# A change to a kernel

A Trainium2 kernel in Tile. Each change is traced through the code before it is run; then its result is given, and at the end why.

## The inputs

From the reference program:

~~~python
D_MODEL = 1024
BATCH = 1
SEQ = 1024
DEPTH = 2
N_MIXERS = 2
HEAD_DIM = 64
N_HEADS = D_MODEL // HEAD_DIM
Q_BLOCK = 128
CONV_WIDTH = 31
CONV_INNER = D_MODEL
FFN_DIM = 2816
FFN_CONV_WIDTH = 3
EPS = 1e-6
N_A = (DEPTH + 1) // 2
N_B = DEPTH // 2
kernel_name = "fox_conformer_convffn_hybrid"
_drawn_inputs = setup_inputs
def setup_inputs(seed: int = 0) -> dict:
    key = jax.random.key(seed)
    ks = iter(jax.random.split(key, 32))
    D, H, C, F = D_MODEL, N_HEADS, CONV_INNER, FFN_DIM
    out_scale = (2 * DEPTH) ** -0.5
    def nrm(shape, scale):
        return jax.random.normal(next(ks), shape, jnp.float32) * scale
    def gain(shape):
        return 1.0 + nrm(shape, 0.02)
    x = jax.random.normal(next(ks), (BATCH, SEQ, D), jnp.float32)
    fg_base = jnp.linspace(0.0, 4.0, H, dtype=jnp.float32)
    return {
        "x": x,
        "fox_norm_g": gain((N_A, D)),
        "fox_w_in": nrm((N_A, D, 3 * D + H), D ** -0.5),
        "fox_b_f": fg_base[None, :] + nrm((N_A, H), 0.1),
        "fox_q_g": gain((N_A, H, HEAD_DIM)),
        "fox_k_g": gain((N_A, H, HEAD_DIM)),
        "fox_w_o": nrm((N_A, D, D), D ** -0.5 * out_scale),
        "conv_norm_g": gain((N_B, D)),
        "conv_w_pw1": nrm((N_B, D, 2 * C), D ** -0.5),
        "conv_b_pw1": nrm((N_B, 2 * C), 0.02),
        "conv_w_dw": nrm((N_B, CONV_WIDTH, C), CONV_WIDTH ** -0.5),
        "conv_b_dw": nrm((N_B, C), 0.02),
        "conv_ln_g": gain((N_B, C)),
        "conv_w_pw2": nrm((N_B, C, D), C ** -0.5 * out_scale),
        "conv_b_pw2": nrm((N_B, D), 0.02),
        "ffn_norm_g": gain((DEPTH, D)),
        "ffn_w_up": nrm((DEPTH, D, 2 * F), D ** -0.5),
        "ffn_w_dw": nrm((DEPTH, FFN_CONV_WIDTH, 2 * F), FFN_CONV_WIDTH ** -0.5),
        "ffn_b_dw": nrm((DEPTH, 2 * F), 0.02),
        "ffn_w_down": nrm((DEPTH, F, D), F ** -0.5 * out_scale),
    }
def setup_inputs(seed=0):
    import zlib
    import numpy as np
    out = dict(_drawn_inputs(seed))
    spreads = {}
    factors = {'fox_norm_g': 7.938,
     'fox_q_g': 8.0,
     'fox_k_g': 8.0,
     'conv_norm_g': 42.18,
     'conv_b_pw1': 40.837,
     'conv_b_dw': 38.148,
     'conv_ln_g': 62.578,
     'conv_b_pw2': 22.042,
     'ffn_norm_g': 4.776,
     'ffn_b_dw': 5.086}
    for name, (base, spread) in spreads.items():
        noise = np.random.default_rng([zlib.crc32(name.encode()), seed]).standard_normal(out[name].shape)
        drawn = base * np.exp(spread * noise) if base else spread * noise
        out[name] = __import__('jax').numpy.asarray(drawn.astype(out[name].dtype))
    for name, factor in factors.items():
        out[name] = (out[name] * factor).astype(out[name].dtype)
    return out
~~~

## The kernel

This version passes the check below. Parts that the changes do not touch are left out, as marked.

~~~python
import itertools
from collections import deque
from contextlib import ExitStack
import concourse.bass as bass
import concourse.tile as tile
from concourse import mybir
from concourse.masks import make_identity
F32 = mybir.dt.float32
F32R = mybir.dt.float32r
BF16 = mybir.dt.bfloat16
AF = mybir.ActivationFunctionType
ALU = mybir.AluOpType
PSUM = bass.MemoryType.PSUM
DRAM = bass.MemoryType.DRAM
P = 128
D = 1024
S = 1024
NH = 16
HD = 64
KT = D // P
NB = S // P
F = 2816
NF = F // P
EPS = 1e-6
def f32(ap):
    return ap.bitcast(F32)
def even(pool, cols, **kw):
    return pool.tile([P, (cols + 63) // 64 * 64], F32, **kw)[:, :cols]
X_BUFS = 6
NC_BUFS = 2
KV_BUFS = 22
WIN_BUFS = 5
WO_POOL = 3
RAW_BUFS = 8
SPLIT_BUFS = 8
# ... lines 36 to 57 stand in the diff
            return
        hi, lo = (t.wp.tile(self.shape, F32R, tag=m, name=t.n(m), bufs=SPLIT_BUFS) for m in ("whi", "wlo"))
        t.nc.scalar.copy(hi, raw)
        t.nc.sync.dma_start(f32(lo), self.lo)
        self.parts = hi, lo
class Half:
    def __init__(self, quarters):
        self.q = quarters
    def at(self, k):
        return self.q[k // 4][:, k % 4, :]
class Trunk:
    def __init__(self, ctx, tc):
        self.tc = tc
        self.nc = tc.nc
        self.ctx = ctx
        self.cp = ctx.enter_context(tc.tile_pool(name="consts", bufs=1, reuse_waits="tile"))
        self.hp = ctx.enter_context(tc.tile_pool(name="ht", bufs=8, reuse_waits="tile"))
        self.mhalf = self.cp.tile([P, 32], F32, name="mhalf")
        self.ident = self.cp.tile([P, P], F32, name="ident")
        make_identity(self.nc, self.ident)
        self.nc.gpsimd.memset(self.mhalf, -0.5)
        self.uid = 0
        self.scales, self.turns = [], []
        self.ahead = []
        self.stores = []
        self.region = None
    def n(self, s):
        self.uid += 1
        return f"{s}_{self.uid}"
    def rows_to_cols(self, pool, psum, tag, dst, rows):
        nc = self.nc
        tot = sum(r.shape[0] for r in rows)
        t = pool.tile([P, P], F32, tag="rows", name=self.n("rows"), bufs=1)
# ... lines 91 to 94 left out
        ps = psum.tile([P, 512], F32, tag=tag, name=self.n("rowsps"))
        nc.tensor.transpose(ps[:, :tot], t[:tot, :], self.ident[:tot, :tot])
        nc.vector.tensor_copy(dst, ps[:, :tot])
    def quarter(self, name, dtype=F32R, late=False):
        pool = self.lp if late else self.hp
        return pool.tile([P, 4, 512], dtype, tag="q", name=self.n(name))
    def ht_half(self, h):
        return tuple(Half([self.quarter(f"{m}{h}") for _ in range(2)]) for m in ("hthi", "htlo"))
    def new_ht(self):
        return [self.ht_half(h) for h in range(2)]
    def rms_rstd(self, pool, ss, n, width):
# ... lines 106 to 123 stand in the diff
            for q in range(KT // 4):
                ps = psum.tile([P, 4, P], F32, tag=tag, name=self.n("nps"))
                for j in range(4):
                    k = 4 * q + j
                    nc.tensor.transpose(ps[:, j, :], t["hn"][:, k * P : (k + 1) * P], self.ident)
                out(q, c, ps)
        if behind is None:
            scale()
            turn()
        else:
            self.scales.append(scale)
            self.turns.append(turn)
    def norms(self, scales, turns):
        def run():
            for _ in range(turns):
                self.turns.pop(0)()
            for _ in range(scales):
                self.scales.pop(0)()
        return Piece(run)
    def store(self, dst, src):
        self.stores.append([2, lambda: self.nc.sync.dma_start(dst, src)])
    def order(self, *engines):
        def run():
            if self.region is not None:
                self.region.__exit__(None, None, None)
            self.region = self.tc.manual_schedule(engines=set(engines) if engines else None)
            self.region.__enter__()
        return Piece(run)
    def trace(self, pieces):
        loaded, ready = deque(), deque()
        raws = 0
        def split():
            nonlocal raws
            p = loaded.popleft()
            while sum(r.tiles for r in ready) + p.tiles > READY + 1:
                run()
            if p.split:
                p.split()
            raws -= p.freed
            ready.append(p)
        def run():
            p = ready.popleft()
            p.run()
            if p.tiles:
                for w in self.stores:
                    w[0] -= 1
                while self.stores and self.stores[0][0] <= 0:
                    self.stores.pop(0)[1]()
# ... lines 172 to 185 left out
    def to_split(self, gain, ht):
        nc = self.nc
        hi, lo = ht
        def out(q, c, ps):
            for j in range(4):
                k = 4 * q + j
                nc.scalar.activation(hi.at(k)[:, c], ps[:, j, :], AF.Copy, scale=gain[:, k : k + 1])
            for j in range(4):
                k = 4 * q + j
                nc.vector.scalar_tensor_tensor(
                    lo.at(k)[:, c], ps[:, j, :], gain[:, k : k + 1], f32(hi.at(k)[:, c]),
# ... lines 197 to 202 stand in the diff
            for j in range(4):
                g = gain[:, 4 * q + j : 4 * q + j + 1]
                if j % 2 == 0:
                    nc.scalar.activation(quarters[q][:, j, c], ps[:, j, :], AF.Copy, scale=g)
                else:
                    nc.vector.tensor_scalar(quarters[q][:, j, c], ps[:, j, :], g, None, op0=ALU.mult)
        return out
    def split(self, hi, lo, raw, vector=False):
        self.nc.scalar.copy(hi, raw)
        (self.nc.vector if vector else self.nc.gpsimd).tensor_tensor(lo, raw, f32(hi), op=ALU.subtract)
    def mm3(self, out, lh, ll, rh, rl, start, stop, more=False):
# ... lines 214 to 217 left out
    def ffn_tables(self, pool, psum, tag, l, w_dw, b_dw):
        tab = even(self.cp, 8 * NF, name=f"ffntab{l}").rearrange("p (a t) -> p a t", a=4)
        for a in range(2):
            rows = []
            for j in (2 * a, 2 * a + 1):
                src = w_dw[l, j] if j < 3 else b_dw[l]
# ... lines 224 to 228 left out
    def load(self, src, shape):
        raw = self.wp.tile(shape, F32, tag="raw", name=self.n("raw"), bufs=RAW_BUFS)
        self.nc.sync.dma_start(raw, src)
        return raw
    def halves(self, raw, shape, vector=False):
        hi = self.wp.tile(shape, F32R, tag="whi", name=self.n("whi"), bufs=SPLIT_BUFS)
        lo = self.wp.tile(shape, F32R, tag="wlo", name=self.n("wlo"), bufs=SPLIT_BUFS)
        self.split(hi, lo, raw, vector)
        return hi, lo
    def split_ahead(self, src, lo):
        nc = self.nc
        shape = list(lo.shape)
        t = {}
        def load():
            t["raw"] = self.wp.tile(shape, F32R, tag="raw", name=self.n("araw"), bufs=RAW_BUFS)
            nc.sync.dma_start(f32(t["raw"]), src)
        def split():
            raw = t["raw"]
            hi = self.wp.tile(shape, F32R, tag="whi", name=self.n("ahi"), bufs=SPLIT_BUFS)
            nc.scalar.copy(hi, f32(raw))
            nc.vector.tensor_tensor(raw, f32(raw), f32(hi), op=ALU.subtract)
            nc.sync.dma_start(lo, f32(raw))
        return Piece(lambda: None, load, split, 1)
    def part(self, m):
        return self.pp.tile([P, 512], F32, tag="part", name=self.n(m), bufs=PART_BUFS)
    def down(self, xs, h, nh, lhs, rows, after=None, los=None):
        nc = self.nc
        m = slice(nh * 512, (nh + 1) * 512)
        pss = []
        def piece(j):
            w = Weight(self, rows[j][:, m], [P, 512], los.get((nh, j)) if los else None)
            a = lhs(j, w)
            both = [x for x in (a, w) if isinstance(x, Weight)]
            def run():
                if j == 0:
                    pss.extend(self.bank("dn") for _ in range(4))
                hi, lo = a.parts if isinstance(a, Weight) else a()
                for b in range(4):
# ... lines 267 to 273 stand in the diff
                tb = 4 * h + b
                nc.vector.tensor_tensor(xs[tb][:, m], xs[tb][:, m], pss[b], op=ALU.add)
                if after is not None:
                    after(tb)
        for j in range(len(rows)):
            yield piece(j)
        yield Piece(add)
    def combine(self, made, keep):
# ... lines 282 to 314 left out
        for begin in (sums, last):
            for i in range(6):
                def run(i=i, begin=begin):
                    if i >= 2:
                        low(i - 2)
                    if 1 <= i < 5:
                        high(i - 1)
                    if i < 4:
                        begin(i)
# ... lines 324 to 329 left out
        return self.pup.tile([P, 512], F32, tag="up", name=self.n(m))
    def early(self, l, keep, w_up):
# ... lines 332 to 334 left out
        def piece(f, j, dst):
            w = Weight(self, wu[:, 4 * j : 4 * j + 4, f * P : (f + 1) * P], [P, 4, P], vector=keep["vector"])
            def run():
                if j == 0:
                    banks[f] = self.bank("e11")
                self.product(banks[f], w, *(m.q[j] for m in keep["ht0"]), j == 0)
                t = self.part("ev")
                nc.scalar.copy(t, banks[f])
                self.store(dst[f], t)
            return Piece(run, w.load, w.split, 1, tiles=1)
        begun, f = keep["begun"], 0
        while begun or (f < NF and not keep["stop"]):
            if f < NF and not keep["stop"] and not keep["hold"]:
                begun.append(f)
                f += 1
                yield piece(f - 1, 0, keep["p1d"])
# ... lines 351 to 357 stand in the diff
        def pair(f):
            fts = (f, NF + f)
            st = {}
            ready = f < keep["done"]
            def loads():
                for a, ft in (("a1", f), ("a2", NF + f)):
                    for j in range(2):
                        st[a + "12"[j]] = self.load(wu[:, 4 * j : 4 * j + 4, ft * P : (ft + 1) * P], shape)
            def total(o, x, y, op):
                st[o] = st[x] if o == "s4" else self.part(o)
                nc.gpsimd.tensor_tensor(st[o], *(st[m].rearrange("p a b -> p (a b)") if m[0] == "a" else st[m]
                                                 for m in ((y, x) if o == "s4" else (x, y))), op=op)
            def fetch(m, src):
                st[m] = self.part(m)
                nc.sync.dma_start(st[m], src[f])
            def taps(s, h, ps):
# ... lines 374 to 380 left out
                else:
                    e = st["e", s]
                    for o, i, j in ((0, 0, 0), (0, 1, 1), (1, 1, 0)):
                        o = acc[:, o : o + 1]
                        nc.scalar.activation(o, e[:, i : i + 1], AF.Identity, bias=o, scale=tap[j])
                for j in (1, 2):
                    nc.vector.scalar_tensor_tensor(
                        acc[:, j:], ps[:, : 512 - j], tap[2 - j], acc[:, j:], op0=ALU.mult, op1=ALU.add
                    )
                if s == 0:
                    nc.scalar.activation(acc, acc, AF.Silu)
                st[s, h] = acc
# ... lines 393 to 399 stand in the diff
                behind = kw.pop("behind", None)
                def split():
                    if sums:
                        sums()
                    w.split()
                    if behind:
                        behind()
                def run():
                    first = ps not in st
                    if first:
                        st[ps] = self.bank(ps)
                    self.product(st[ps], w, *fac[right], first)
                    after()
# ... lines 413 to 447 left out
            out = {
                6: piece("s2", "t2", "y", p6, sums=s12, behind=s4, freed=3 if ready else 2),
                5: piece("s1", "t1", "z", p5), 7: piece("s3", "t3", "y", p7),
                4: piece("a22", "t4", "y", p4, freed=1), 3: piece("s4", "b22", "z", p3),
            }
            if ready:
                out[6].load, out[6].raws = loads, 4
            else:
                out[1] = piece("a11", "b11", "x", p1, freed=0)
                out[1].load, out[1].raws = loads, 4
                out[2] = piece("a12", "b21", "x", lambda: taps(0, 0, st["x"]), freed=1)
            return out
# ... lines 460 to 485 stand in the diff
    def attn(self, wst0, x_in, gain, w_in, b_f, q_g, k_g, extra=lambda *a: None, early=lambda: None):
        nc, tc = self.nc, self.tc
        W = 3 * P + NH
        with ExitStack() as st:
            xp = st.enter_context(tc.tile_pool(name="ax", bufs=X_BUFS, reuse_waits="tile"))
            sp = st.enter_context(tc.tile_pool(name="asm", bufs=2, reuse_waits="tile"))
            cp = st.enter_context(tc.tile_pool(name="ac", bufs=1, reuse_waits="tile"))
            small = wst0.enter_context(tc.tile_pool(name="aend", side="right", bufs=1, reuse_waits="tile")).tile(
                [P, 56], F32, name="asmall"
            )
            kp = self.kp = wst0.enter_context(tc.tile_pool(name="akv", side="right", bufs=KV_BUFS, reuse_waits="tile"))
            wst = ExitStack()
            wp = wst.enter_context(tc.tile_pool(name="aw", side="right", bufs=2, reuse_waits="tile"))
            dr = self.ctx.enter_context(tc.tile_pool(name="adram", bufs=1, space=DRAM))
            pj = st.enter_context(tc.tile_pool(name="ppj", bufs=2, space=PSUM, reuse_waits="tile"))
            pss = st.enter_context(tc.tile_pool(name="pss", bufs=2, space=PSUM, reuse_waits="tile"))
            ptr = st.enter_context(tc.tile_pool(name="ptr", bufs=3, space=PSUM, reuse_waits="tile"))
            pov = st.enter_context(tc.tile_pool(name="pov", bufs=1, space=PSUM, reuse_waits="tile"))
# ... lines 504 to 506 left out
            def load_w(p, q):
                wid = W if p == 0 else 3 * P
                hi, lo, raw = (
                    wp.tile([P, 2 * W + 32], dt, tag=m, name=self.n(m), bufs=n)[:, : 2 * wid].rearrange(
# ... lines 511 to 524 left out
            def load_x(t):
                xt = xp.tile([P, D], F32, tag="nct", name=self.n("xin"), bufs=NC_BUFS)
                nc.sync.dma_start(xt, x_in[t * P : (t + 1) * P, :])
                return xt
            first = [load_x(0)]
            gains = small[:, : 3 * KT]
# ... lines 531 to 535 left out
            gain = gains[:, :KT]
# ... lines 537 to 558 left out
            ht = self.new_ht()
            def load_norm(t):
                xt = first[t] if t < 2 else load_x(t)
# ... lines 562 to 569 left out
            def project(p, ws, t):
# ... lines 571 to 576 left out
                ps = pj.tile([P, 512], F32, tag="pj", name=self.n("pj"))
# ... lines 578 to 593 left out
                ss = sp.tile([P, 4], F32, tag="ss4", name=self.n("ss4"), bufs=8)
# ... lines 595 to 622 left out
            def cum():
# ... lines 624 to 635 left out
                ps = [pss.tile([P, 512], F32, tag="s", name=self.n("cum_ps"))[:, : NB * NH] for _ in range(2)]
# ... lines 637 to 650 left out
            def softmax_rows(p, h, g, nct):
                ds = pairs[p]
                prow = {}
                for i in (2 * g, 2 * g + 1):
# ... lines 655 to 658 left out
                    for bank in range(g // 2 + 1):
                        ps = pss.tile([P, 512], F32, tag="s", name=self.n("s"))
# ... lines 661 to 727 left out
            def attn_units(p):
                st = {}
                def first(g, h):
                    if h not in st:
                        nct = xp.tile([P, S], F32, tag="nct", name=self.n("nct"), bufs=NC_BUFS)
                        nc.sync.dma_start(nct, ncd[2 * p + h : 2 * p + h + 1, :].partition_broadcast(P))
                        st[h] = nct
                    st[g, h] = softmax_rows(p, h, g, st[h])
# ... lines 736 to 744 left out
            late = []
            def fetch(hf, k0, k1):
                if hf not in ot:
                    ot[hf] = self.ht_half(hf)
                for q in range(2):
                    j0, j1 = max(k0, 4 * q), min(k1, 4 * q + 4)
                    for a in range(2 if j0 < j1 else 0):
                        nc.sync.dma_start(
                            f32(ot[hf][a].q[q][:, j0 - 4 * q : j1 - 4 * q, :]),
                            otd[a][j0:j1, :, hf * 512 : (hf + 1) * 512].rearrange("k p s -> p k s"),
                        )
# ... lines 756 to 789 left out
    def wo_load(self, raws, w_o, k, pool=None, vector=False):
        raw = raws.tile([P, D], F32, tag="raw", name=self.n("raw"), bufs=3)
# ... lines 792 to 805 left out
    def attn_out(self, x_in, xs, ot, ws, after):
        nc, tc = self.nc, self.tc
        with ExitStack() as st:
            dp = st.enter_context(tc.tile_pool(name="wops", bufs=2, space=PSUM, reuse_waits="tile"))
            for tb in range(NB):
# ... lines 811 to 814 left out
                for nh in range(2):
                    m = slice(nh * 512, (nh + 1) * 512)
                    ps = dp.tile([P, 512], F32, tag="wo", name=self.n("wops"))
# ... lines 818 to 825 left out
    def conv_tables(self, pool, psum, tag, b_pw1, w_dw, b_dw, ln_g):
# ... lines 827 to 830 left out
        rows = w_dw.rearrange("j (t p) -> (j t) p", p=P)
# ... lines 832 to 842 left out
    def conv(self, xs, xd, h, ht, w_pw1, los, taps, vec, w_pw2, halo, after):
# ... lines 844 to 851 left out
        def glu(ct):
            pss = [None, None]
            def piece(s, q):
                c0 = s * D + ct * P
                w = Weight(self, wv[:, 4 * q : 4 * q + 4, c0 : c0 + P], [P, 4, P], los[2 * ct + s][q])
                def run():
                    if q == 0:
                        pss[s] = self.bank("pw1")
                    lh, ll = w.parts
                    hhi, hlo = ht[h]
                    for j in range(4):
                        k = 4 * q + j
                        self.mm3(pss[s], lh[:, j, :], ll[:, j, :], hhi.at(k), hlo.at(k), k == 0, k == KT - 1)
                return Piece(run, w.load, w.split, 1, tiles=1)
            def gate():
                sg = self.part("sg")
                nc.scalar.activation(sg, pss[1], AF.Sigmoid, bias=vec[:, 1, ct : ct + 1])
                u = self.up_.tile([P, H + 512], F32, tag="u", name=self.n("u"), bufs=2)
                nc.scalar.copy(u[:, 0:H], halo[:, ct, :])
                nc.vector.scalar_tensor_tensor(
                    u[:, H:], pss[0], vec[:, 0, ct : ct + 1], sg, op0=ALU.add, op1=ALU.mult
                )
                if h == 0:
                    nc.scalar.copy(halo[:, ct, :], u[:, 512:])
                us[ct] = u
# ... lines 877 to 883 stand in the diff
            tap = lambda j: taps[:, j, ct : ct + 1]
            def some(i0, i1):
                if i0 == 0:
                    t["u"] = us.pop(ct)
                    t["acc"] = self.pst.tile([P, 512], F32, tag="t", name=self.n("cacc"))
                    t["pacc"] = self.part("pacc")
                    t["done"] = 0
                u, acc, pacc = t["u"], t["acc"], t["pacc"]
                win = lambda j: u[:, j : j + 512]
                if i0 == 0:
                    nc.scalar.activation(pacc, win(0), AF.Identity, bias=vec[:, 2, ct : ct + 1], scale=tap(0))
                for i in range(i0, i1):
                    j = n_pool + i
                    if i == 0:
                        nc.vector.tensor_scalar(acc, win(j), tap(j), None, op0=ALU.mult)
                    else:
                        nc.vector.scalar_tensor_tensor(acc, win(j), tap(j), acc, op0=ALU.mult, op1=ALU.add)
                    while t["done"] < min(n_pool - 1, (n_pool - 1) * (i + 1) // (nv - 2)):
                        t["done"] += 1
                        p = self.part("prod")
                        nc.scalar.activation(p, win(t["done"]), AF.Copy, scale=tap(t["done"]))
                        nc.gpsimd.tensor_tensor(pacc, pacc, p, op=ALU.add)
            def end():
                if ct == 0:
                    st["yq"] = [self.quarter("y", F32, late=True) for _ in range(2)]
                    st["sqa"] = self.part("sqa")
# ... lines 910 to 919 stand in the diff
            else:
# ... lines 921 to 935 stand in the diff
            def squares():
                ss = self.pst.tile([P, 512], F32, tag="t", name=self.n("ssps"))
                for b in range(4):
                    nc.tensor.matmul(
                        ss[:, b : b + 1], st["sqa"][:, b * P : (b + 1) * P], ones[:, 0:1], start=True, stop=True
                    )
                r = st["r"] = self.up_.tile([P, 4], F32, tag="r", name=self.n("r"), bufs=1)
                nc.vector.tensor_copy(r, ss[:, 0:4])
                self.rms_rstd(None, r, D, 4)
                dg = st["dg"] = self.part("dg")
# ... lines 946 to 962 left out
            for ct in range(0, KT + 2, 2):
                def some(ct=ct):
                    for c in (ct, ct + 1):
                        if c < KT:
                            scale(c)
                    for c in (ct - 2, ct - 1):
                        if c >= 0:
                            low(c)
                yield Piece(some)
        def rest():
            for nh in range(2):
                for p in self.down(
                    xs, h, nh, lambda k, w: lambda: (st["z"][0].at(k), st["z"][1].at(k)),
                    [w_pw2[k * P : (k + 1) * P, :] for k in range(KT)], after if nh == 1 else None,
                ):
                    yield p
# ... lines 979 to 1000 stand in the diff
    T = Trunk(ctx, tc)
    tabs = []
    gtab = even(T.cp, 3 * KT, name="gtab")
    gains = [gtab[:, i * KT : (i + 1) * KT] for i in range(3)]
    def tables(pool, psum, tag):
        vs = (a["ffn_norm_g"][0], a["conv_norm_g"][0], a["ffn_norm_g"][1])
        T.rows_to_cols(pool, psum, tag, gtab, [v.rearrange("(t p) -> t p", p=P) for v in vs])
        for l in range(2):
            tabs.append(T.ffn_tables(pool, psum, tag, l, a["ffn_w_dw"], a["ffn_b_dw"]))
        tabs.append(
# ... lines 1011 to 1014 left out
    def early():
        pool = wst.enter_context(tc.tile_pool(name="woa", side="right", bufs=1, reuse_waits="tile"))
        wop.append(pool)
        wo.extend(T.wo_load(pool, a["fox_w_o"][0], k, pool) for k in range(WO_POOL))
        wo.extend(T.wo_load(pool, a["fox_w_o"][0], k) for k in range(WO_POOL, 6))
    ot = T.attn(wst, a["x"][0], a["fox_norm_g"][0], a["fox_w_in"][0], a["fox_b_f"][0], a["fox_q_g"][0],
                     a["fox_k_g"][0], tables, early)
    taps, vec = tabs[2]
    T.lp = ctx.enter_context(tc.tile_pool(name="late", bufs=6, reuse_waits="tile"))
    T.scr = ctx.enter_context(tc.tile_pool(name="scr", bufs=1, reuse_waits="tile"))
    dram = ctx.enter_context(tc.tile_pool(name="xdram", bufs=1, space=DRAM))
# ... lines 1026 to 1032 stand in the diff
    def normer(gain, keep, late=False):
        def after(tb):
            if tb == 0:
# ... lines 1036 to 1046 stand in the diff
            p = next(gen, STOP)
            if p is STOP:
                return False
            yield p
        return True
    def both(a, b, n, m):
        while (yield from some(a, n)):
            yield from some(b, m)
    def turned(gen, n=1):
# ... lines 1056 to 1058 left out
        yield from some(gen, n)
        yield T.norms(1, 1)
        yield from some(gen, 2 * n)
        yield T.norms(0, 1)
        yield from some(gen, n)
        yield T.norms(0, 1)
    w_up = a["ffn_w_up"]
    def begin(l, keep):
        keep.update(
            done=0, begun=[], hold=False, stop=False, vector=False, p1d=[dram.tile([P, 512], F32, name=f"p1d{l}_{f}") for f in range(NF)],
# ... lines 1069 to 1093 stand in the diff
    keep = {"xd": xds[0]}
    T.attn_out(a["x"][0], xs, ot, wo, normer(gains[0], keep))
# ... lines 1096 to 1101 stand in the diff
    halo = even(T.cs, KT * (a["conv_w_dw"].shape[1] - 1), name="halo").rearrange("p (k e) -> p k e", k=KT)
    nc.gpsimd.memset(halo, 0.0)
    T.ones = T.cs.tile([P, P], F32, name="ones")
    nc.gpsimd.memset(T.ones, 1.0)
    w_pw1 = a["conv_w_pw1"][0]
    pwlo = [[dram.tile([P, 4, P], F32, name=f"pwlo{i}_{q}") for q in range(2)] for i in range(2 * KT)]
    dnlo = {}
    for ct in range(KT):
        for s in range(2):
            for q in range(2):
# ... lines 1112 to 1119 stand in the diff
                return T.split_ahead(src, dnlo[i])
            T.ahead.append(make)
    keep1 = {"xd": xds[2]}
# ... lines 1123 to 1171 stand in the diff
        while keep1["begun"]:
# ... lines 1173 to 1178 stand in the diff
        yield from ffn_up(1, keep1, first, downs[0], True)
        for d in downs:
            yield from d
    T.trace(pieces())
_INS = ["x", "fox_norm_g", "fox_w_in", "fox_b_f", "fox_q_g", "fox_k_g", "fox_w_o", "conv_norm_g", "conv_w_pw1",
        "conv_b_pw1", "conv_w_dw", "conv_b_dw", "conv_ln_g", "conv_w_pw2", "conv_b_pw2", "ffn_norm_g", "ffn_w_up",
        "ffn_w_dw", "ffn_b_dw", "ffn_w_down"]
_OUT = (1, S, D)
# ... lines 1187 to 1201 left out
~~~

## The check

Each version is built for the chip and then run in the instruction-level simulator with its race detector on. The run must end, and the outputs must be finite and agree with the reference within bounds. A version can fail by a data race, a semaphore race, a deadlock, NaN or inf, wrong values, a read of memory that it has not written, or a refusal by the build. The simulator fills memory that was never written with NaN and refuses most reads of bytes that still belong to an earlier tile. Tile gives a tile its slot at its first write; tiles of one tag take their slots in the order in which the code first writes them, while other ready work may be reordered; a deadlock over slots is found when the kernel is built.

## Change 1, to the kernel above

~~~diff
--- before.py
+++ after.py
@@ -36,22 +36,31 @@
 PART_BUFS = 14
 HN_BUFS = 2
 N_POOL = 10
-CONV_DOWN = (4, 1)
-CONV_FILL = (6, 1)
+BEAT = 3.6
 LAG = 3
 READY = 5
 AHEAD = 5
+ORDERED = 10
 class Piece:
-    def __init__(self, run, load=None, split=None, raws=0, freed=None, tiles=0):
-        self.run, self.load, self.split = run, load, split
+    def __init__(self, run, load=None, split=None, raws=0, freed=None, tiles=0, vector=0):
+        self.run, self.load, self.split, self.vector = run, load, split, vector
         self.raws, self.freed, self.tiles = raws, raws if freed is None else freed, tiles
 class Weight:
-    def __init__(self, t, src, shape, lo=None, vector=False):
-        self.t, self.src, self.shape, self.lo, self.vector = t, src, shape, lo, vector
+    def __init__(self, t, src, shape, lo=None, vector=False, hi=None):
+        self.t, self.src, self.shape, self.lo, self.vector, self.hi = t, src, shape, lo, vector, hi
+        self.raws = 0 if hi is not None else 1
     def load(self):
-        self.raw = self.t.load(self.src, self.shape)
+        if self.raws:
+            self.raw = self.t.load(self.src, self.shape)
     def split(self):
         t = self.t
+        if not self.raws:
+            self.parts = tuple(
+                t.wp.tile(self.shape, F32R, tag=m, name=t.n(m), bufs=SPLIT_BUFS) for m in ("whi", "wlo")
+            )
+            for part, src in zip(self.parts, (self.hi, self.lo)):
+                t.nc.sync.dma_start(f32(part), src)
+            return
         raw = self.src() if callable(self.src) else self.raw
         if self.lo is None:
             self.parts = t.halves(raw, self.shape, self.vector)
@@ -106,18 +115,22 @@
         nc = self.nc
         nc.gpsimd.tensor_scalar(ss, ss, 1.0 / n, EPS, op0=ALU.mult, op1=ALU.add)
         nc.gpsimd.tensor_tensor(ss, ss, self.mhalf[:, :width], op=ALU.pow)
-    def norm_block(self, scr, psum, tag, xt, out, tb, stag="scr", behind=None):
+    def norm_block(self, scr, psum, tag, xt, out, tb, stag="scr", behind=None, gains=None):
         nc = self.nc
         c = slice((tb % 4) * P, (tb % 4 + 1) * P)
         t = {}
         def scale():
             ss = scr.tile([P, 1], F32, tag="ss", name=self.n("ss"), bufs=8)
             hn = t["hn"] = scr.tile(
-                [P, D], F32, tag=stag, name=self.n("hn"), **({} if stag != "scr" else {"bufs": HN_BUFS})
+                [P, D], F32, tag=stag, name=self.n("hn"), **({} if stag == "x" else {"bufs": HN_BUFS})
             )
             nc.scalar.activation(hn, xt, AF.Square, accum_out=ss)
             self.rms_rstd(scr, ss, D, 1)
-            nc.vector.tensor_scalar(hn, xt, ss[:, 0:1], None, op0=ALU.mult)
+            if gains is None:
+                nc.vector.tensor_scalar(hn, xt, ss[:, 0:1], None, op0=ALU.mult)
+            for i, g in enumerate(gains or ()):
+                m = slice(i * 512, (i + 1) * 512)
+                nc.vector.scalar_tensor_tensor(hn[:, m], xt[:, m], ss[:, 0:1], g, op0=ALU.mult, op1=ALU.mult)
             if behind is not None:
                 behind()
         def turn():
@@ -197,6 +210,17 @@
                     op0=ALU.mult, op1=ALU.subtract,
                 )
         return out
+    def to_split_as_is(self, ht):
+        nc = self.nc
+        def out(q, c, ps):
+            hi, lo = (m.q[q][:, :, c] for m in ht)
+            nc.scalar.copy(hi, ps)
+            nc.vector.tensor_tensor(lo, ps, f32(hi), op=ALU.subtract)
+        return out
+    def to_whole_as_is(self, quarters):
+        nc = self.nc
+        copies = (nc.scalar.copy, nc.vector.tensor_copy)
+        return lambda q, c, ps: copies[q](quarters[q][:, :, c], ps)
     def to_whole(self, gain, quarters):
         nc = self.nc
         def out(q, c, ps):
@@ -267,7 +291,8 @@
                     c = slice(b * P, (b + 1) * P)
                     self.mm3(pss[b], hi[:, c], lo[:, c], *w.parts, j == 0, j == len(rows) - 1)
             return Piece(
-                run, lambda: [x.load() for x in both], lambda: [x.split() for x in both], len(both), tiles=len(both)
+                run, lambda: [x.load() for x in both], lambda: [x.split() for x in both], sum(x.raws for x in both),
+                tiles=len(both), vector=sum(x.vector for x in both),
             )
         def add():
             for b in range(4):
@@ -351,7 +376,7 @@
             if len(begun) > 2 or keep["stop"] or keep["hold"] or f == NF:
                 keep["done"] += 1
                 yield piece(begun.pop(0), 1, keep["c11d"])
-    def up(self, l, fac, w_up, tab, actd, keep):
+    def up(self, l, fac, w_up, tab, actd, keep, actlo=None):
         nc = self.nc
         wu = w_up[l].rearrange("(k p) f -> p k f", p=P)
         shape = [P, 4, P]
@@ -393,7 +418,14 @@
             def gated(h):
                 a, b = st.pop((0, h)), st.pop((1, h))
                 nc.vector.tensor_tensor(b, a, b, op=ALU.mult)
-                self.store(actd[f][:, h * 512 : (h + 1) * 512], b)
+                if h == 0 or actlo is None or ready:
+                    self.store(actd[f][:, h * 512 : (h + 1) * 512], b)
+                    return
+                hi, lo = (self.pp.tile([P, 512], F32R, tag="part", name=self.n(m), bufs=PART_BUFS) for m in ("ah", "al"))
+                self.split(hi, lo, b, True)
+                actlo[f] = self.dram.tile([P, 512], F32, name=f"actlo{f}")
+                self.store(actd[f][:, 512:], f32(hi))
+                self.store(actlo[f], f32(lo))
             def piece(left, right, ps, after, **kw):
                 w = Weight(self, lambda: st[left] if left[0] == "a" else st[left].rearrange("p (a b) -> p a b", a=4), shape)
                 sums = kw.pop("sums", None)
@@ -460,26 +492,22 @@
         before = {}
         for f in range(NF):
             now = pair(f)
-            for i in (1, 6):
-                if i in now:
-                    yield now[i]
-            for i in (4, 3):
-                if before:
-                    yield before[i]
-            for i in (2, 5, 7):
-                if i in now:
-                    yield now[i]
-            if 1 in now:
-                for _ in range(min(AHEAD, len(self.ahead))):
+            for n, p in enumerate(now.get(i) if i not in (4, 3) else before.get(i) for i in (1, 6, 4, 3, 2, 5, 7)):
+                if p:
+                    yield p
+                if 1 in now and n >= 7 - AHEAD and self.ahead:
                     yield self.ahead.pop(0)()
             before = now
         yield STOP
         yield before[4]
         yield STOP
         yield before[3]
-    def down_acts(self, xs, l, h, actd, w_down, after, los=None):
+    def down_acts(self, xs, l, h, actd, w_down, after, los=None, actlo=None):
         def act(f, w):
-            return Weight(self, actd[f][:, h * 512 : (h + 1) * 512], [P, 512], vector=w.lo is None)
+            src = actd[f][:, h * 512 : (h + 1) * 512]
+            if actlo and f in actlo:
+                return Weight(self, None, [P, 512], actlo[f], hi=src)
+            return Weight(self, src, [P, 512], vector=w.lo is None)
         rows = [w_down[l, f * P : (f + 1) * P, :] for f in range(NF)]
         for nh in range(2):
             yield from self.down(xs, h, nh, act, rows, after if nh == 1 else None, los)
@@ -877,7 +905,7 @@
             for s in range(2):
                 for q in range(2):
                     yield piece(s, q)
-            yield Piece(gate)
+            yield Piece(gate, vector=1)
         def taps_of(ct):
             nv = C - n_pool
             t = {}
@@ -910,10 +938,10 @@
                 y = ys[ct] = st["yq"][ct // 4][:, ct % 4, :]
                 nc.vector.tensor_tensor(y, t["acc"], t["pacc"], op=ALU.add)
             for i in range(0, nv, 3):
-                yield Piece(lambda i=i: some(i, min(i + 3, nv)))
+                yield Piece(lambda i=i: some(i, min(i + 3, nv)), vector=min(3, nv - i))
                 if i == 6 and ct > 0:
                     yield Piece(lambda: square(ct - 1))
-            yield Piece(end)
+            yield Piece(end, vector=1)
         def square(ct):
             if ct == 0:
                 nc.scalar.activation(st["sqa"], ys[ct], AF.Square)
@@ -921,15 +949,26 @@
                 sq = self.part("sq")
                 nc.scalar.activation(sq, ys[ct], AF.Square)
                 nc.gpsimd.tensor_tensor(st["sqa"], st["sqa"], sq, op=ALU.add)
-        def first():
+        def first(fill):
+            beat = 0
             yield from glu(0)
-            if h == 1:
-                yield from glu(1)
             for ct in range(KT):
-                if ct + 1 < KT and (h, ct) != (1, 0):
-                    yield from alternate(taps_of(ct), glu(ct + 1), 1)
-                else:
-                    yield from taps_of(ct)
+                gates = glu(ct + 1) if ct + 1 < KT else iter(())
+                turn = 0
+                for t in taps_of(ct):
+                    while beat > 0:
+                        p = None
+                        for g in ([gates] + fill)[:: -1 if turn else 1]:
+                            p = p or next(g, None)
+                        if not p:
+                            beat = 0
+                            break
+                        turn = 1 - turn
+                        yield p
+                        beat += p.vector - (BEAT if p.tiles else 0)
+                    yield t
+                    beat += t.vector
+                yield from gates
             yield Piece(lambda: square(KT - 1))
         def norm():
             ones = self.ones
@@ -979,22 +1018,11 @@
                     if nh == 0:
                         nh = 2
                         yield Piece(lambda: self.fetch_x(xs, xd, h))
-        return first(), norm(), rest()
+        return first, norm(), rest()
     def fetch_x(self, xs, xd, h):
         for tb in range(4 * h, 4 * h + 4):
             self.x_tiles(xs, tb)
             self.nc.sync.dma_start(xs[tb], xd[tb])
-def alternate(a, b, n, m=1):
-    live = [a, b]
-    while live:
-        for g, c in ((a, n), (b, m)):
-            for _ in range(c):
-                if g in live:
-                    p = next(g, STOP)
-                    if p is STOP:
-                        live.remove(g)
-                        break
-                    yield p
 STOP = object()
 def trunk(ctx, tc, a):
     nc = tc.nc
@@ -1026,7 +1054,7 @@
     actd = [dram.tile([P, S], F32, name=f"actd{f}") for f in range(NF)]
     xds = [[dram.tile([P, D], F32, name=f"xd{i}_{t}") for t in range(NB)] for i in range(3)]
     pst = ctx.enter_context(tc.tile_pool(name="pst", side="right", bufs=2, space=PSUM, reuse_waits="tile"))
-    T.pst = pst
+    T.pst, T.dram = pst, dram
     with tc.high_priority(600):
         wo.extend(T.wo_load(wop[0], a["fox_w_o"][0], k, vector=True) for k in range(6, KT))
     xs = [None] * NB
@@ -1036,11 +1064,14 @@
                 keep["ht0"] = T.ht_half(0)
             if tb == 4:
                 keep["b12"], keep["b22"] = (T.quarter(m, F32, late=True) for m in ("b12", "b22"))
+            put = lambda: nc.sync.dma_start(keep["xd"][tb], xs[tb])
+            if late:
+                out = T.to_split_as_is(keep["ht0"]) if tb < 4 else T.to_whole_as_is((keep["b12"], keep["b22"]))
+                T.norm_block(T.more if tb % 2 else T.scr, pst, "t", xs[tb], out, tb, behind=put, gains=gain)
+                return
             out = T.to_split(gain, keep["ht0"]) if tb < 4 else T.to_whole(gain, (keep["b12"], keep["b22"]))
-            put = lambda: nc.sync.dma_start(keep["xd"][tb], xs[tb])
-            T.norm_block(T.scr, pst, "t", xs[tb], out, tb, behind=put if late else None)
-            if not late:
-                put()
+            T.norm_block(T.scr, pst, "t", xs[tb], out, tb)
+            put()
         return after
     def some(gen, n):
         for _ in range(n):
@@ -1069,25 +1100,26 @@
             c11d=[dram.tile([P, 512], F32, name=f"c11d{l}_{f}") for f in range(NF)],
         )
     def ffn_up(l, keep, first, then, late):
-        keep["vector"] = True
+        keep["vector"] = not late
         if late:
             yield from turned(first)
         fac = {}
         combine = T.combine(fac, keep)
-        for n in (2, 1):
+        for n in (1, 1) if late else (2, 1):
             for _ in range(6):
                 yield from some(combine, 1)
                 yield from some(first, n)
         keep["stop"] = True
         yield from first
-        yield T.order(PE)
-        for p in T.up(l, fac, w_up, tabs[l], actd, keep):
+        for i, p in enumerate(T.up(l, fac, w_up, tabs[l], actd, keep, None if late else actlo)):
+            if i == ORDERED:
+                yield T.order(PE)
             if p is STOP:
                 yield from some(then, 1)
             else:
                 yield p
-    def ffn_down(l, h, xd, after, los=None):
-        for i, p in enumerate(T.down_acts(xs, l, h, actd, a["ffn_w_down"], after, los)):
+    def ffn_down(l, h, xd, after, los=None, actlo=None):
+        for i, p in enumerate(T.down_acts(xs, l, h, actd, a["ffn_w_down"], after, los, actlo)):
             yield p
             if i == 3:
                 yield Piece(lambda: T.fetch_x(xs, xd, h))
@@ -1096,6 +1128,7 @@
     wst.close()
     T.wp = ctx.enter_context(tc.tile_pool(name="wp", bufs=1, reuse_waits="tile"))
     T.pp = ctx.enter_context(tc.tile_pool(name="parts", bufs=1, reuse_waits="tile"))
+    T.more = ctx.enter_context(tc.tile_pool(name="more", bufs=1, reuse_waits="tile"))
     T.up_ = ctx.enter_context(tc.tile_pool(name="conv", bufs=1, reuse_waits="tile"))
     T.cs = ctx.enter_context(tc.tile_pool(name="csm", bufs=1, reuse_waits="tile"))
     T.pup = ctx.enter_context(tc.tile_pool(name="pup", bufs=6, space=PSUM, reuse_waits="tile"))
@@ -1112,8 +1145,8 @@
                 c0 = s * D + ct * P
                 src = w_pw1.rearrange("(k p) n -> p k n", p=P)[:, 4 * q : 4 * q + 4, c0 : c0 + P]
                 T.ahead.append(lambda src=src, lo=pwlo[2 * ct + s][q]: T.split_ahead(src, lo))
-    for nh in range(2):
-        for f in range(NF):
+    for f in range(NF):
+        for nh in range(2):
             src = a["ffn_w_down"][0, f * P : (f + 1) * P, nh * 512 : (nh + 1) * 512]
             def make(src=src, i=(nh, f)):
                 dnlo[i] = dram.tile([P, 512], F32, name=f"dnlo{i[0]}_{i[1]}")
@@ -1123,49 +1156,67 @@
     begin(0, keep)
     begin(1, keep1)
     hc = {}
-    b2 = []
+    actlo = {}
+    b2, grows = [], []
     def conv_norm(tb):
         if tb % 4 == 0:
             hc[tb // 4] = T.ht_half(tb // 4)
+        bias = list(b2)
         def behind():
             for nh in range(2):
                 m = slice(nh * 512, (nh + 1) * 512)
-                nc.vector.tensor_tensor(xs[tb][:, m], xs[tb][:, m], b2[nh], op=ALU.add)
+                nc.vector.tensor_tensor(xs[tb][:, m], xs[tb][:, m], bias[nh], op=ALU.add)
             nc.sync.dma_start(xds[1][tb], xs[tb])
-        T.norm_block(T.scr, pst, "t", xs[tb], T.to_split(gains[1], hc[tb // 4]), tb, behind=behind)
-    def fetch_b2():
-        for nh in range(2):
-            b2.append(T.part("b2"))
-            nc.sync.dma_start(b2[nh], a["conv_b_pw2"][0][nh * 512 : (nh + 1) * 512].partition_broadcast(P))
+        out = T.to_split_as_is(hc[tb // 4])
+        T.norm_block(T.more if tb % 2 else T.scr, pst, "t", xs[tb], out, tb, behind=behind, gains=list(grows))
+    def fetch(rows, src):
+        def run():
+            rows.clear()
+            for nh in range(2):
+                rows.append(T.part("rows"))
+                nc.sync.dma_start(rows[nh], src[nh * 512 : (nh + 1) * 512].partition_broadcast(P))
+        return Piece(run)
     def conv(h):
         return T.conv(xs, xds[1], h, hc, w_pw1, pwlo, taps, vec, a["conv_w_pw2"][0], halo,
-                      normer(gains[2], keep1, True))
+                      normer(grows, keep1, True))
     def out(tb):
         nc.sync.dma_start(a["out"][0, tb * P : (tb + 1) * P, :], xs[tb])
     PE = mybir.EngineType.PE
     def pieces():
+        conv_rows = ((grows, a["conv_norm_g"][0]), (b2, a["conv_b_pw2"][0]))
         yield T.order()
         down0 = ffn_down(0, 0, xds[0], conv_norm)
         yield from ffn_up(0, keep, T.early(0, keep, w_up), down0, False)
         yield T.order()
-        yield Piece(fetch_b2)
+        for r in conv_rows:
+            yield fetch(*r)
         yield from down0
-        down1 = ffn_down(0, 1, xds[0], conv_norm, dnlo)
+        down1 = ffn_down(0, 1, xds[0], conv_norm, dnlo, actlo)
         yield from turned(down1)
         main0, norm0, rest0 = conv(0)
-        yield from both(main0, down1, *CONV_DOWN)
-        yield from some(down1, 4)
+        yield from main0([down1])
+        yield from some(down1, 3)
         yield from some(norm0, 1)
         yield from some(down1, 3)
         yield from both(norm0, down1, 1, 2)
+        for r in conv_rows:
+            yield fetch(*r)
         yield from down1
         yield from turned(rest0)
-        yield from rest0
         main1, norm1, rest1 = conv(1)
+        fill = [rest0]
+        main1 = main1(fill)
+        yield fetch(grows, a["ffn_norm_g"][1])
+        for p in main1:
+            yield p
+            if p.tiles and not rest0.gi_frame:
+                break
+        fill.clear()
         yield from turned(main1, 2)
         first = T.early(1, keep1, w_up)
-        yield from both(main1, first, *CONV_FILL)
-        yield from some(first, 6)
+        fill.append(first)
+        yield from main1
+        yield from some(first, 2)
         yield from some(norm1, 1)
         yield from some(first, 3)
         keep1["hold"] = True
@@ -1173,6 +1224,7 @@
             yield from some(norm1, 1)
             yield from some(first, 1)
         keep1["hold"] = False
+        yield fetch(grows, a["ffn_norm_g"][1])
         yield from norm1
         yield from rest1
         downs = [ffn_down(1, h, xds[2], out) for h in range(2)]
~~~

### Trace

1. Hunks in order.
   - Constants: `BEAT`, `ORDERED` added. `Piece.vector`, and `Weight.hi`/`raws`: a weight with `hi` fills "whi"/"wlo" by DMA and takes no "raw" slot.
   - `norm_block`: `gains`, and the `stag` test.
   - `to_split_as_is` and `to_whole_as_is`: PSUM to quarters.
   - `down`: raw sums and `vector`.
   - `up`/`gated`: "ah"/"al" in tag "part", stores to `actd[f][:, 512:]` and `actlo[f]`. The `up` order changes, with `ahead` pieces interleaved. `down_acts` gains `actlo`.
   - Conv: `first(fill)` paced by `beat`.
   - `T.dram`; `normer` late path; `ffn_up` pacing, `vector` flag and place of `order(PE)`.
   - Pool `more`; `ahead` order of `dnlo`; `fetch` of gain rows into "part"; main sequence.

2. `Weight` with `hi`. Does raw accounting still agree? `load` does nothing when `raws` is 0, and `down` passes `sum(x.raws for x in both)`, which is 1 for (hi act, w) and 2 otherwise. `freed` defaults to the same number. `tiles=len(both)` stays 2, matching two "whi" and two "wlo" slots. The counts agree with the slots used.

3. Who writes `actlo[f]`? In `gated(1)`, for an f that is not `ready`, `self.split(hi, lo, b, True)` writes ah = round(b) and al = b − ah. Then `self.store(actd[f][:, 512:], f32(hi))` and `self.store(actlo[f], f32(lo))`.
   - For `ready` f the full `b` is stored and f is absent from `actlo`, so `if actlo and f in actlo` picks the raw path.
   - The lookup happens when the generator reaches piece j. down1 starts after all of down0's 47 pieces (2·(22+1)+1), so every `gated` has been traced, f=21 included.
   - Delayed stores need two tile pieces, and down0 supplies 44.
   - For h=0, `actlo` is None and columns 0:512 are always whole. Layer 1 passes None, so `actd` holds whole values again. No f is read under the wrong meaning.

4. Operands: ah and al are F32R [P,512], the size of the other "part" tiles. The copy is on ScalarE and the subtract on VectorE, both in SBUF. `to_split_as_is` gives VectorE one PSUM input (`ps`) and one SBUF input, within the Trainium skill's PSUM rule of at most one PSUM tensor input. Shapes are [P,4,128] on both sides. GpSimd, used in layer 1 with `keep["vector"]` False, subtracts SBUF raw and hi only. All legal.

5. Gain rows: which row does each scale read? The late `normer` passes `grows` itself, and `scale` iterates it when run; `conv_norm` snapshots `list(grows)` and `list(b2)`.
   - First trip: conv_norm_g and conv_b_pw2 are fetched before `yield from down0`. tb 0–3 are snapshotted in down0's add and scaled in `turned(down1)`.
   - Middle: both are fetched again before `yield from down1`, and tb 4–7 are scaled in `turned(rest0)`. If down1's last add came earlier, the older tiles hold the same values.
   - Then `fetch(grows, ffn_norm_g[1])` precedes `main1`. rest0's tb 0–3 scale in `turned(main1, 2)` with ffn rows.
   - Last: the refetch has the same source and serves rest1's tb 4–7 in `turned(first)`.
   - `rows.clear()` changes only the list; snapshots keep their tiles. Gain is applied once: `to_*_as_is` no longer multiplies.

6. `first(fill)`: can it lose or repeat pieces? glu(0) has five pieces. For ct=0, `gates` is glu(1). A tap piece adds 3; the loop takes a gate tile (−3.6), then taps again, and alternates with `fill`.
   - `yield from gates` drains glu(ct+1) before ct+1 starts, so `us.pop(ct)` finds its u. Live u tiles are ct and ct+1, matching `bufs=2`. At ct=7 gates are empty.
   - Could `main1` end before rest0, dropping rest0 when `fill.clear()` runs? Per ct, 21 tap units, one end and one gate give 23; 8 cts give about 184, or 51 tiles at 3.6. Gates take 28, leaving about 23 for `fill`. rest0 has 16 tile pieces in all, some taken by `turned`. It ends first, its exhaustion makes `gi_frame` None, and the break follows on a tile piece.

7. PSUM "up" banks, six slots. main0 with down1 holds four "dn" and two "pw1"; main1 with rest0 the same. `add` precedes the next `j == 0` in program order, and `gate` precedes the next glu. After `fill.clear()`, early holds at most three begun banks plus two. Six is never exceeded.

8. Quarters. hp has eight. hc[0] is done after main0. During rest0 and main1, hc[1] is live; ht0 of layer 1 is first written by turns in `turned(main1, 2)`, after rest0's products are traced. How z is placed is in lines left out. Every row that needs a slot follows the earlier readers in traced order.

9. "ahead": per f that is not ready, n = 2..6 pops five, as before, so at least the 32 `pwlo` pieces come first on the same trips. `dnlo` order changes, but `los.get((nh, j))` returns None for an absent one, and the raw path serves it.

10. Space for `more`: two hn (8192 B) plus eight ss. By tag: hp 65536, lp 49152, wp 49152, parts 28672, scr about 8448, conv about 4384, csm 1536, consts about 3700. That is about 205.7 KiB before and 214 KiB after, against the skill's ≈208 usable. The `x_tiles` storage and the builder's scratch setting (lines 1187 to 1201) are left out, so the real limit for this build is not on the page. The new pool opens only after `wst.close()`, but the concern stays open.

11. "part" slots: at most four rows beside sqa, pacc, sg and prods in conv is below 14. In `up`, b is exchanged for ah and al, one more until the store. The rest of `up`'s users are left out, so deadlock there is not shown.

12. Weighing: values, banks and row lifetimes close. The riskiest new access is the hi/lo reload of `actd[f][:, 512:]` beside `actlo[f]`, closed by `if actlo and f in actlo` with the `ready` test in `gated`. Residual risks are a build refusal for space (step 10), then a slot deadlock in "part". No printed line makes either certain, so the forecast is a pass.

Verdict before the run: it passes the check (chance of passing: 70 in 100).

### Result

The version was refused by the build.

~~~text
ValueError: Not enough space for pool "more" with 8.25 kb per partition, max_allocated=0 in MemoryType.SB. There was 7.71875 kb per partition left
  Pool allocated at kernel.py:1131
  line 1250, in kernel: with tile.TileContext(nc, schedule_with_timeline_sim=True) as tc, ExitStack() as ctx:
~~~

## Trying a fix

Step 10 names this fault. Its two hn tiles and eight ss slots are the message's 8.25 kb; 7.71875 kb remain before `T.up_` and `T.cs` open. `HN_BUFS = 2` doubles hn in both pools, although the parity of `tb` already separates neighbours. One per pool suffices.

~~~diff
--- before.py
+++ after.py
@@ -35,5 +35,5 @@
 SPLIT_BUFS = 8
 PART_BUFS = 14
-HN_BUFS = 2
+HN_BUFS = 1
 N_POOL = 10
 BEAT = 3.6
~~~

"scr" and "more" shrink to 4.25 kb each, so 11.72 kb are free before "more" and 7.47 after it, against about 5.8 for "conv" and "csm". The earlier kernel held at most two deferred hn tiles; consecutive `tb` now use opposite pools. Undeferred norms scale and turn at once, so one slot cannot lock them. Left-out `turned` lines and step 11's "part" slots remain the risk. Chance of passing: 77 in 100.

The patched version passed the check.

The run confirms that both pools now fit and that the check ends clean; the patched version was not run on a chip. The patch cures the fault, as the storage itself shrinks. It gives up the two extra `hn` slots that `more` was to bring, and undeferred norms in `T.scr` keep one `hn` instead of two. Keeping `HN_BUFS = 2` and dropping `more` is another place to mend.

## Why change 1 failed

The deciding rule is the builder's own: a pool must fit in what is left of the partition at the line that opens it, whatever is released later, and the pools opened after it must fit too. Before the change no `more` stood between "parts" and "conv", so the same space had to hold only "conv" and "csm".

On a chip. The build refuses this version, so no program exists and nothing reaches a chip.

The trace in hindsight. Step 10 went wrong in its closing, not in its arithmetic. It left the concern open because `x_tiles` and lines 1187 to 1201 are left out, but unseen SBUF storage could only raise the total. Only a DMA scratch smaller than the skill's 16 KiB could have made room, and nothing printed supports one.

Taking the Trainium skill's SBUF page at its word (224 KiB less 16 KiB), about 2.3 KiB was free by step 10's tags. The message bears this out: 208 KiB less 7904 B is 205088 B in use, and hp, lp, wp, parts and scr give 200960 B, leaving 4128 B, close to the 3700 B put down for consts.

Step 12 then ranked the refusal as residual and forecast a pass, although step 10's total was about 6 KiB above the limit it quoted. Step 2 also has a slip that does not decide the case: its "2 otherwise" and "stays 2" hold for the pieces of `down_acts` only. In the conv's `rest`, `lhs` returns a lambda, so `both` holds one `Weight`, and the raw sum and `tiles` are 1. The slot deadlock in "part" feared in step 11 rests on lines that the patched version keeps, and the check reported none there.

To carry over. When a change opens another SBUF pool, add up the pools live at that line in bytes, with `bufs` and padding, and those opened after it that live beside it, and compare with about 208 KiB. If the printed tags alone exceed it, forecast a refusal, since left-out tiles can only add.
